# A change to a kernel

A Trainium2 kernel in Tile. Each change is traced through the code before it is run; then its result is given, and at the end why.

## The inputs

From the reference program:

~~~python
D_MODEL = 1024
BATCH = 1
SEQ = 256
DEPTH = 2
N_HEADS = 16
HEAD_DIM = D_MODEL // N_HEADS
ROPE_DIM = HEAD_DIM // 4
ROPE_THETA = 500000.0
ATTN_SCALE = HEAD_DIM ** -0.5
DILATED_PAIRS = ((128, 1), (512, 4), (2048, 16))
N_DIL = len(DILATED_PAIRS)
BAND_BLOCK = 128
MOBA_BLOCK = 256
MOBA_TOPK = 3
MOBA_QCHUNK = 128
D_FF = 2816
CONV_WIDTH = 3
RMS_EPS = 1e-6
N_LAYERS_A = (DEPTH + 1) // 2
N_LAYERS_B = DEPTH // 2
kernel_name = "hybrid_dilated_moba_convffn"
_drawn_inputs = setup_inputs
def setup_inputs(seed: int = 0) -> dict:
    key = jax.random.key(seed)
    ks = jax.random.split(key, 16)
    hd_all = N_HEADS * HEAD_DIM
    def w(k, shape, fan_in):
        return jax.random.normal(k, shape, jnp.float32) * fan_in ** -0.5
    def gain(k, shape):
        return 1.0 + 0.1 * jax.random.normal(k, shape, jnp.float32)
    return {
        'x': jax.random.normal(ks[0], (BATCH, SEQ, D_MODEL), jnp.float32),
        'attn_norm': gain(ks[1], (DEPTH, D_MODEL)),
        'a_w_qkv': w(ks[2], (N_LAYERS_A, D_MODEL, 3 * N_DIL * hd_all), D_MODEL),
        'a_q_norm': gain(ks[3], (N_LAYERS_A, N_DIL, HEAD_DIM)),
        'a_k_norm': gain(ks[4], (N_LAYERS_A, N_DIL, HEAD_DIM)),
        'a_w_o': w(ks[5], (N_LAYERS_A, hd_all, D_MODEL), hd_all),
        'b_w_qkv': w(ks[6], (N_LAYERS_B, D_MODEL, 3 * hd_all), D_MODEL),
        'b_q_norm': gain(ks[7], (N_LAYERS_B, HEAD_DIM)),
        'b_k_norm': gain(ks[8], (N_LAYERS_B, HEAD_DIM)),
        'b_w_o': w(ks[9], (N_LAYERS_B, hd_all, D_MODEL), hd_all),
        'ffn_norm': gain(ks[10], (DEPTH, D_MODEL)),
        'ffn_w_up': w(ks[11], (DEPTH, D_MODEL, 2 * D_FF), D_MODEL),
        'ffn_conv_w': w(ks[12], (DEPTH, CONV_WIDTH, 2 * D_FF), CONV_WIDTH),
        'ffn_conv_b': 0.01 * jax.random.normal(ks[13], (DEPTH, 2 * D_FF), jnp.float32),
        'ffn_w_down': w(ks[14], (DEPTH, D_FF, D_MODEL), D_FF),
    }
def setup_inputs(seed=0):
    import zlib
    import numpy as np
    out = dict(_drawn_inputs(seed))
    spreads = {}
    factors = {'a_q_norm': 2.836,
     'a_k_norm': 2.823,
     'b_q_norm': 3.488,
     'b_k_norm': 3.897,
     'ffn_conv_b': 5.261}
    for name, (base, spread) in spreads.items():
        noise = np.random.default_rng([zlib.crc32(name.encode()), seed]).standard_normal(out[name].shape)
        drawn = base * np.exp(spread * noise) if base else spread * noise
        out[name] = __import__('jax').numpy.asarray(drawn.astype(out[name].dtype))
    for name, factor in factors.items():
        out[name] = (out[name] * factor).astype(out[name].dtype)
    return out
~~~

## The kernel

This version passes the check below. Parts that the changes do not touch are left out, as marked.

~~~python
from contextlib import ExitStack
import numpy as np
import concourse.bass as bass
import concourse.tile as tile
from concourse import mybir
from concourse.masks import make_identity
from concourse._compat import with_exitstack
F32 = mybir.dt.float32
F32R = mybir.dt.float32r
I32 = mybir.dt.int32
AF = mybir.ActivationFunctionType
ALU = mybir.AluOpType
AX = mybir.AxisListType
P = 128
D = 1024
S = 256
NH = 16
HD = 64
NG = 3
DFF = 2816
NFB = DFF // P
PK = 8 + 128 + 128 + 2 * 8 * NFB
EPS = 1e-6
HS = 4
SW = HS * HD
NSEC = NH // HS
NEG = -1.0e30
PAIRS = ((128, 1), (512, 4), (2048, 16))
RAW, WB, QB, TB, AHEAD = 6, 8, 5, 6, 5
WARM, GN = 8, 16
LATE = 12
PUMPS = (0, 0, 0, 1, 1, 1, 1, 1, 1, 1, 1, 1, 1, 0, 1, 1)
PART_TURNS = 80
PART = {"step_C": 0, "step_A": 1, "step_T": 2, "transpose": 3}, {"step_A": 0, "step_C": 1}
PLANS = (14, 24), (14, 20), (16, 24)
LATER = (0, 1), (2, 3)
C_TURN = (34, 30, 33)
V_TURN = {3: (0, 2), 1: (0, 3)}
OUT_UNITS = ((0, 0), (0, 1), (1, 0), (1, 1), (0, 2), (1, 2), (0, 3), (1, 3))
OUT_ORDER = (((1, (0, 0), (0, 1)), (1, (1, 0), (1, 1), (0, 2)), (2, (0, 3)), (0, (1, 2)), (1, (0, 4)), (0, (0, 5)), (0, (0, 6)),
              (0, (0, 7)), (0, (1, 3)), (1, (1, 4)), (1, (1, 5)), (0, (1, 6)), (0, (1, 7))),
             ((1, (0, 0)), (1, (0, 1)), (1, (0, 2)), (1, (0, 3)), (1, (1, 0)), (1, (0, 4)), (1, (0, 5)), (1, (0, 6)), (1, (0, 7)), (1, (1, 1)),
              (1, (1, 2)), (1, (1, 3)), (1, (1, 4)), (1, (1, 5)), (0, (1, 6)), (0, (1, 7))))
def r32(ap):
    return ap.bitcast(F32)
class Stream:
    def __init__(self, nc, pool, srcs):
        self.nc, self.pool, self.srcs = nc, pool, srcs
        self.raw, self.parts = [], []
        self.taken = self.free = self.done = 0
        self.gone = set()
    def load(self, n=RAW):
        while len(self.raw) < min(len(self.srcs), self.done + n):
            src = self.srcs[len(self.raw)]
            t = self.pool.tile(list(src.shape), F32, name="raw", bufs=RAW)
            if len(src.shape) > 3 and src.shape[2] > 1:
                for i in range(src.shape[1]):
                    self.nc.sync.dma_start(t[:, i], src[:, i])
            else:
                self.nc.sync.dma_start(t, src)
            self.raw.append(t)
    def half(self, k):
        i, h = divmod(k, 2)
        raw = self.raw[i]
        if h == 0:
            self.parts.append([self.pool.tile(list(raw.shape), F32R, name=n, bufs=WB) for n in ("whi", "wlo")])
        hi, lo = self.parts[i]
        if i == 0:
            self.nc.scalar.activation(hi[:, h, 0], raw[:, h, 0], AF.Copy)
            self.nc.vector.tensor_copy(hi[:, h, 1], raw[:, h, 1])
        else:
            self.nc.scalar.activation(hi[:, h], raw[:, h], AF.Copy)
        self.nc.vector.tensor_sub(lo[:, h], raw[:, h], r32(hi[:, h]))
        if h == 1:
            self.done += 1
            self.load()
    def start(self, n=1):
        for _ in range(n):
            if len(self.parts) < min(len(self.srcs), self.free + WB):
                raw = self.raw[len(self.parts)]
                hi = self.pool.tile(list(raw.shape), F32R, name="whi", bufs=WB)
                lo = self.pool.tile(list(raw.shape), F32R, name="wlo", bufs=WB)
                self.nc.scalar.activation(hi, raw, AF.Copy)
                self.parts.append((hi, lo))
    def finish(self, n=WB, end=None):
        while self.done < (len(self.parts) if end is None else end) and n > 0:
            n -= 1
            hi, lo = self.parts[self.done]
            self.nc.vector.tensor_sub(lo, self.raw[self.done], r32(hi))
            self.done += 1
            self.load()
    def pump(self, n=1):
        self.start(n)
        self.finish()
    def take(self, n):
        while len(self.parts) < self.taken + n:
            k = len(self.parts)
            self.pump()
            assert len(self.parts) > k
        self.taken += n
        self.finish(self.taken - self.done)
        return [(i, *self.parts[i]) for i in range(self.taken - n, self.taken)]
    def release(self, *units):
        self.gone.update(u[0] for u in units)
        while self.free in self.gone:
            self.free += 1
@with_exitstack
def trunk_kernel(ctx, tc, x, a_w_qkv, a_w_o, b_w_qkv, b_w_o, ffn_norm, ffn_w_up, ffn_w_down, pack, mask_a, mask_b,
                 x_t, out):
    nc = tc.nc
    cp = ctx.enter_context(tc.tile_pool(name="cp", bufs=1))
    wp = ctx.enter_context(tc.tile_pool(name="wp", bufs=1))
    bp = ctx.enter_context(tc.tile_pool(name="bp", bufs=1))
    sp = ctx.enter_context(tc.tile_pool(name="sp", bufs=1))
    ps = ctx.enter_context(tc.tile_pool(name="ps", bufs=1, space=bass.MemoryType.PSUM))
    ctx.enter_context(tc.manual_schedule())
    def qkv_cols(w, k0, nk, c0, n, stride):
        row = w.shape[1]
        return bass.AP(tensor=w.tensor, offset=w.offset + k0 * P * row + c0,
                       ap=[[row, P], [P * row, nk], [stride, n], [1, SW]])
    def qkv_units(w, ng):
        h3 = ng * NH * HD
        for sec in range(NSEC):
            opening = ng == 3 and sec == 0
            if opening:
                yield from (bass.AP(tensor=w.tensor, offset=w.offset + k * P * w.shape[1],
# ... lines 127 to 137 left out
    def out_units(w):
        wv = w.rearrange("(k p) n -> p k n", p=P)
        for n, u in OUT_UNITS:
            yield wv[:, 2 * u:2 * u + 2, n * 512:(n + 1) * 512]
    NPAIR = NFB // 2
    NT = 3
    def downs_after(f, j, e):
        bs = (2 * f - 4, 2 * f - 3)
        if not e or f not in range(2, NPAIR - NT + 2):
            return ()
        return bs[j:j + 1] if f > 2 else bs if j else ()
# ... lines 149 to 161 left out
    ws = Stream(nc, wp, [u for l, (q, ng, o) in enumerate(((a_w_qkv[0], NG, a_w_o[0]), (b_w_qkv[0], 1, b_w_o[0])))
                         for it in (qkv_units(q, ng), out_units(o), ffn_units(l)) for u in it])
    now = [0]
    first, pre, mid, post = {}, {}, {}, {}
    def at(table, dt, fn, *args):
        table.setdefault(now[0] + dt, []).append((fn, args))
    def turn(fn, pump=2, crowded=False):
        t = now[0]
        end = len(ws.parts) if t >= LATE else None
        n = min(pump, 1 if len(ws.parts) - ws.taken >= AHEAD else 2)
        if not crowded:
            ws.start(n)
        for f, a in first.pop(t, ()):
            f(*a)
        ws.finish(1, end)
        for f, a in pre.pop(t, ()):
            f(*a)
        if crowded:
            ws.start(n)
        ws.finish(end=end)
        if fn is not None:
            fn()
        late = post.pop(t, [])
        order = PART[t >= PART_TURNS]
        late.sort(key=lambda fa: order.get(fa[0].__name__, len(order)))
        for f, a in late:
            f(*a)
        now[0] += 1
    xg = cp.tile([P, GN + 2 * D], F32, name="xr")
    gn = xg[:, 0:GN].rearrange("p (l k) -> p l k", l=2)
    xr = xg[:, GN:].rearrange("p (c n) -> p c n", c=2)
    x_T = xg[:, GN:].rearrange("p (k t) -> p k t", t=S)
    def warm_table(func):
        nc.scalar.activation(sp.tile([P, 1], F32, name="wt", bufs=1), ones, func)
    def gain_row(l):
        g = cp.tile([P, D], F32, name="gain", bufs=1)
        nc.gpsimd.dma_start(g, ffn_norm[l:l + 1, :].to_broadcast([P, D]))
        return g
    def load_T(k, nk):
        cols = slice(GN + k * S if k else 0, GN + (k + nk) * S)
        nc.sync.dma_start(xg[:, cols], x_t[:, cols])
    load_T(0, 1)
    plain = bp.tile([P, 512], F32, name="qk", bufs=5)
    nc.vector.memset(plain[:, 0:P], 1.0)
    warm = ps.tile([P, 512], F32, name="S", bufs=4)
    for i in range(WARM):
        nc.tensor.matmul(warm[:, 0:P], plain[:, 0:P], plain[:, 0:P], start=True, stop=True)
    ident = cp.tile([P, P], F32, name="ident")
    make_identity(nc, ident)
    ones = cp.tile([P, 1], F32, name="ones")
    nc.gpsimd.memset(ones, 1.0)
    mhalf = cp.tile([P, 2 * HS], F32, name="mhalf")
# ... lines 214 to 218 left out
    pk = cp.tile([P, PK], F32, name="pk")
    nc.sync.dma_start(pk[:, 0:264], pack[:, 0:264])
    mA = cp.tile([P, 768], F32, name="mA")
    mB = cp.tile([P, 384], F32, name="mB")
# ... lines 223 to 226 left out
    CG = cp.tile([P, 2, 4, 2, 16], F32, name="CG")
    SG = cp.tile([P, 2, 4, 2, 16], F32, name="SG")
    gqk = cp.tile([P, 4], F32, name="gqk")
    def gain_tables(l, eng):
        tab, m0, m1 = ((tabs[0], 0, 6), (tabs[1], 6, 8))[l]
        for c in range(2):
            n = m1 - m0
            g = gbf[:, m0:m1]
            o = CG[:, c].rearrange("p g j d -> p (g j) d")[:, m0:m1]
            eng.tensor_mul(o, tab[:, c, 0:1, :].to_broadcast([P, n, 16]), g)
            o = SG[:, c].rearrange("p g j d -> p (g j) d")[:, m0:m1]
            eng.tensor_mul(o[:, :, 0:8], tab[:, c, 1:2, 0:8].to_broadcast([P, n, 8]), g[:, :, 8:16])
            eng.tensor_mul(o[:, :, 8:16], tab[:, c, 1:2, 8:16].to_broadcast([P, n, 8]), g[:, :, 0:8])
    def key_gains():
        nc.gpsimd.tensor_mul(gqk, gcol[:, 0, :], gcol[:, 1, :])
        nc.gpsimd.tensor_scalar(gqk, gqk, HD ** -0.5, None, op0=ALU.mult)
        nc.gpsimd.memset(gqk[0:16, :], HD ** -0.5)
        nc.gpsimd.memset(gqk[64:80, :], HD ** -0.5)
    def rsqrt_pool(ssq, scale, eps, keep=None, eng=nc.gpsimd):
        n = ssq.shape[-1]
        v = sp.tile([P, 2 * HS], F32, name="rs_v", bufs=2)[:, 0:n]
        eng.tensor_scalar(v, ssq, scale, eps, op0=ALU.mult, op1=ALU.add)
        y = sp.tile([P, 2 * HS], F32, name="rs_y", bufs=4)[:, 0:n] if keep is None else keep
        nc.gpsimd.tensor_tensor(y, v, mhalf[:, 0:n], op=ALU.pow)
        return y
    class Norm:
        def __init__(self, dst, c):
            self.dst, self.c = dst, c
            self.acc = sp.tile([P, 2], F32, name="nacc", bufs=2)
        def square(self, h):
            junk = sp.tile([P, 512], F32, name="sq", bufs=2)
            nc.scalar.activation(junk, xr[:, self.c, h * 512:(h + 1) * 512], AF.Square,
                                 accum_out=self.acc[:, h:h + 1])
        def flip(self, src, name="acc", bufs=3):
            t = ps.tile([P, 512], F32, name=name, bufs=bufs)
            for k in range(4):
                nc.tensor.transpose(t[:, k * P:(k + 1) * P], src[:, k * P:(k + 1) * P], ident)
            return t
    class FullNorm(Norm):
        def __init__(self, dst, c, gain):
            super().__init__(dst, c)
            self.gain = gain
        def scale(self):
            ssq = sp.tile([P, 1], F32, name="rn_s", bufs=4)
            nc.gpsimd.tensor_add(ssq, self.acc[:, 0:1], self.acc[:, 1:2])
            r = rsqrt_pool(ssq, 1.0 / D, EPS, sp.tile([P, 1], F32, name="rn_r", bufs=4))
            self.xn = []
            for h in range(2):
                xn = bp.tile([P, 512], F32, name="qk", bufs=5)
                sl = slice(h * 512, (h + 1) * 512)
                nc.vector.scalar_tensor_tensor(xn, xr[:, self.c, sl], r, self.gain[:, sl], op0=ALU.mult, op1=ALU.mult)
                self.xn.append(xn)
        def transpose(self, h):
            split_T(self.dst, h * 4, 4, self.c, self.flip(self.xn[h]))
    class LateNorm(Norm):
        def __init__(self, dst, c, gain):
            super().__init__(dst, c)
            self.gain = gain
        def scale(self):
            self.ssq = sp.tile([P, 1], F32, name="rn_s", bufs=4)
            nc.gpsimd.tensor_add(self.ssq, self.acc[:, 0:1], self.acc[:, 1:2])
            self.offset()
            self.factor()
        def offset(self):
            self.eps = sp.tile([P, 1], F32, name="rn_e", bufs=4)
            nc.gpsimd.tensor_scalar(self.eps, self.ssq, EPS / D, EPS * EPS, op0=ALU.mult, op1=ALU.add)
        def factor(self):
            self.r = rsqrt_pool(self.ssq, 1.0 / D, EPS, sp.tile([P, 1], F32, name="rn_r", bufs=4))
        def transpose(self, h):
            xg = bp.tile([P, 512], F32, name="qk", bufs=5)
            t = self.flip(xr[:, self.c, h * 512:(h + 1) * 512], "S", 4)
            g = self.gain[:, h * 4:h * 4 + 4, None].to_broadcast([P, 4, P])
            nc.vector.tensor_mul(xg.rearrange("p (k t) -> p k t", t=P), t.rearrange("p (k t) -> p k t", t=P), g)
            split_T(self.dst, h * 4, 4, self.c, xg)
    class FirstNorm:
        def __init__(self, dst, gain):
            self.dst, self.gain, self.sq = dst, gain, []
            self.ssq, self.e = (sp.tile([P, 2], F32, name=n, bufs=1) for n in ("rn_s2", "rn_e2"))
        def split(self, k):
            hi, lo, g = self.dst[:, k, 0], self.dst[:, k, 1], self.gain[:, k:k + 1]
            nc.scalar.activation(hi, x_T[:, k], AF.Copy, scale=g)
            nc.vector.scalar_tensor_tensor(lo, x_T[:, k], g, r32(hi), op0=ALU.mult, op1=ALU.subtract)
        def square(self, k):
            sq = bp.tile([P, 2, S], F32, name="qk", bufs=5)
            nc.scalar.activation(sq, x_T[:, k:k + 2], AF.Square)
            self.sq.append(sq)
            if k % 4:
                a, b = self.sq[-2:]
                nc.vector.tensor_add(a, a, b)
                if k == 6:
                    nc.vector.tensor_add(self.sq[0], self.sq[0], a)
        def fold(self):
            nc.vector.tensor_add(self.sq[0][:, 0], self.sq[0][:, 0], self.sq[0][:, 1])
        def sums(self):
            acc = ps.tile([P, 512], F32, name="S", bufs=4)
            for c in range(2):
                nc.tensor.matmul(acc[:, c:c + 1], self.sq[0][:, 0, c * P:(c + 1) * P], ones, start=True, stop=True)
            nc.scalar.activation(self.ssq, acc[:, 0:2], AF.Copy)
            nc.gpsimd.tensor_scalar(self.e, self.ssq, EPS / D, EPS * EPS, op0=ALU.mult, op1=ALU.add)
        def factors(self):
            self.rt = rsqrt_pool(self.ssq, 1.0 / D, EPS, sp.tile([P, 2], F32, name="rn_r2", bufs=1))
        def of(self, c):
            return FirstChunk(self, c)
    class FirstChunk:
        def __init__(self, both, c):
            self.both, self.c = both, c
            self.eps = both.e[:, c:c + 1]
        @property
        def r(self):
            return self.both.rt[:, self.c:self.c + 1]
    def split_T(dst, k0, nk, c, src_ps, spread=False):
        if spread:
            d = dst[:, k0:k0 + nk].rearrange("p k j (i a c) -> p j c k a i", a=2, c=2)[:, :, c]
            hi, lo = d[:, 0], d[:, 1]
            s = src_ps[:, 0:nk * P].rearrange("p (k a i) -> p k a i", a=2, i=64)
        else:
            cs = slice(c * P, (c + 1) * P)
            hi, lo = dst[:, k0:k0 + nk, 0, cs], dst[:, k0:k0 + nk, 1, cs]
            s = src_ps[:, 0:nk * P].rearrange("p (k t) -> p k t", t=P)
        nc.scalar.activation(hi, s, AF.Copy)
        nc.vector.tensor_sub(lo, s, r32(hi))
    def new_T():
        return cp.tile([P, 8, 2, S], F32R, name="xT", bufs=2)
    def new_acc():
        return ps.tile([P, 512], F32, name="acc", bufs=3)
    def mm3(acc, T, k, c, hi, lo, first, last):
        cs = slice(c * P, (c + 1) * P)
        nc.tensor.matmul(acc, T[:, k, 0, cs], hi, start=first, stop=False)
        nc.tensor.matmul(acc, T[:, k, 1, cs], hi, start=False, stop=False)
        nc.tensor.matmul(acc, T[:, k, 0, cs], lo, start=False, stop=last)
    def attention(xT, norms, ng, g0, mask):
        dil = ng == 3
        moff = 3 * P if dil else P
        aT = new_T()
        def product(done, bank=None):
            box = {}
            def part(c, u):
                def go():
                    if c == 0:
                        box[u] = ws.take(2)
                    if u == 0:
                        box["acc", c] = new_acc() if bank is None or c else ps.tile([P, 512], F32, name=bank, bufs=4)
                    for i, (_, hi, lo) in enumerate(box[u]):
                        if i == 1:
                            for f, a in mid.pop(now[0], ()):
                                f(*a)
                        for kk in range(2):
# ... lines 374 to 381 left out
            for c in range(2):
                for u in (0, 2):
                    yield part(c, u)
        def opening(dones):
            accs = []
            def part(k):
                def go():
                    if k == 0:
                        accs.extend([new_acc(), new_acc()] if g == 0 else
                                    [new_acc(), ps.tile([P, 512], F32, name="O", bufs=1)] for g in range(2))
                    unit, = ws.take(1)
                    for g in range(2):
                        if g == 1:
                            for f, a in mid.pop(now[0], ()):
                                f(*a)
                        hi, lo = (w[:, g].rearrange("p j n -> p (j n)") for w in unit[1:])
                        for i, w in ((0, hi), (1, hi), (0, lo)):
                            for c in range(2):
                                nc.tensor.matmul(accs[g][c], xT[:, k, i, c * P:(c + 1) * P], w,
                                                 start=(k == 0 and i == 0 and w is hi), stop=(k == 7 and w is lo))
                    ws.release(unit)
                    if k == 7:
# ... lines 404 to 407 left out
            for k in range(8):
                yield part(k)
        def qk_block(sec, g, res, rq):
            res.append(None)
            def done(c, acc, late=None):
                qk = bp.tile([P, 512], F32, name="qk", bufs=5)
                if late is None:
                    squares(acc, c, qk)
                nc.scalar.activation(qk, acc, AF.Copy)
                if late is not None:
                    at(post, late, squares, qk, c, qk)
            def squares(src, c, qk):
                sq = sp.tile([P, 512], F32, name="sq", bufs=2)
                nc.scalar.activation(sq, src, AF.Square)
                at(first, 1, head_sums, c, qk, sq)
            def head_sums(c, qk, sq):
                ssq = sp.tile([P, 8], F32, name="qssq", bufs=2)
                nc.vector.tensor_reduce(ssq, sq.rearrange("p (h d) -> p h d", d=HD), axis=AX.X, op=ALU.add)
                t4 = qk.rearrange("p (j h d) -> p j h d", j=2, d=HD)
                ra = sp.tile([P, 2, HS, 16], F32, name="ra", bufs=1)
                rb = sp.tile([P, 2, HS, 16], F32, name="rb", bufs=1)
                cg = CG[:, c, g0 + g]
                sg = SG[:, c, g0 + g]
                nc.vector.tensor_mul(ra, t4[:, :, :, 0:16], cg[:, :, None, :].to_broadcast([P, 2, HS, 16]))
                rs = rsqrt_pool(ssq, 1.0 / HD, norms[c].eps, eng=nc.vector)
                for lo_, hi_ in ((0, 8), (8, 0)):
                    nc.vector.tensor_mul(rb[:, :, :, lo_:lo_ + 8], t4[:, :, :, hi_:hi_ + 8],
                                         sg[:, :, None, lo_:lo_ + 8].to_broadcast([P, 2, HS, 8]))
                nc.vector.tensor_add(t4[:, :, :, 0:16], ra, rb)
                at(first, 1, factors, c, qk, rs)
            def factors(c, qk, rs):
                h0 = 0 if dil else HS
                if not dil:
                    rq[c] = rs
                t3 = qk.rearrange("p (h d) -> p h d", d=HD)[:, h0:]
                nc.vector.tensor_mul(t3, t3, rs[:, h0:, None].to_broadcast([P, 8 - h0, HD]))
                at(post, 2 if dil and sec == 0 else 1, transpose, c, qk)
            def transpose(c, qk):
                if c == 0:
                    if dil and g > 0:
                        res[g] = [bp.tile([P, 2, 2, P], F32R, name="t0", bufs=TB) for _ in range(2)]
                    elif dil:
                        res[g] = [bp.tile([P, 2, 2, S], F32R, name="kT", bufs=QB) for _ in range(2)]
                    else:
                        res[g] = (bp.tile([P, 2, 2, P], F32R, name="t0", bufs=TB),
                                  bp.tile([P, 2, 2, P], F32R, name="t0", bufs=TB),
                                  bp.tile([P, 2, 2, S], F32R, name="kT", bufs=QB))
                tp = ps.tile([P, 512], F32, name="S", bufs=4) if dil and sec == 0 and g < 2 else new_acc()
                for i in range(4):
                    nc.tensor.transpose(tp[:, i * P:(i + 1) * P], qk[:, i * P:(i + 1) * P], ident)
                q = tp[:, 0:2 * P].rearrange("p (r t) -> p r t", r=2)
                k = tp[:, 2 * P:4 * P].rearrange("p (r t) -> p r t", r=2)
                gk = gqk[:, g0 + g:g0 + g + 1]
                cs = slice(c * P, (c + 1) * P)
                copies, subs = [], []
                def plain(t0):
                    copies.extend(((r32(t0[:, 0]), q, 1.0), (r32(t0[:, 1]), k, gk)))
                def split(hi, lo, src, scale):
                    copies.append((hi, src, 1.0 if scale is None else scale))
                    subs.append((hi, lo, src, scale))
                if dil and g > 0:
                    plain(res[g][c])
                elif dil:
                    qT, kT = res[g]
                    split(kT[:, :, 0, cs], kT[:, :, 1, cs], k, gk)
                    split(qT[:, 0, :, cs], qT[:, 1, :, cs], q, None)
                else:
                    t0, q1, kT = res[g]
                    split(kT[:, :, 0, cs], kT[:, :, 1, cs], k, gk)
                    if c == 0:
                        plain(t0)
                    else:
                        split(q1[:, 0], q1[:, 1], q, None)
                for o, src, scale in copies:
                    nc.scalar.activation(o, src, AF.Copy, scale=scale)
                at(first, 1, second_parts, subs)
            def second_parts(subs):
                for hi, lo, src, scale in subs:
                    if scale is None:
                        nc.vector.tensor_sub(lo, src, r32(hi))
                    else:
                        nc.vector.scalar_tensor_tensor(lo, src, scale, r32(hi), op0=ALU.mult, op1=ALU.subtract)
            return done
        def new_v():
            return bp.tile([P, 2, SW], F32, name="v2", bufs=4)
        def v_first(res):
            def done(c, acc):
                rt = norms[c].r
                t = res[c][1] if res[c] else new_v()
                res[c] = [bp.tile([P, SW], F32, name="v1", bufs=4), t]
                nc.scalar.activation(res[c][0], acc[:, 0:SW], AF.Copy, scale=rt)
                for a in range(2):
                    r = slice(a * 64, (a + 1) * 64)
                    nc.scalar.activation(t[r, a], acc[r, SW:2 * SW], AF.Copy, scale=rt[r])
            yield from product(done)
        def v_last(both):
            def done(c, acc):
                rt = norms[c].r
                if not dil:
                    t = new_v()
                    nc.scalar.activation(t, acc.rearrange("p (s n) -> p s n", s=2), AF.Copy, scale=rt)
                for i, res in enumerate(both):
                    if not dil:
                        res[c] = [t[:, i]]
                        continue
                    if not res[c]:
                        res[c] = [None, new_v()]
                    t = res[c][1]
                    for a in range(2):
                        r = slice(a * 64, (a + 1) * 64)
                        nc.scalar.activation(t[64 - a * 64:128 - a * 64, a], acc[r, i * SW:(i + 1) * SW], AF.Copy,
                                             scale=rt[r])
            yield from product(done)
        O, weights, starts = {}, {}, []
        def step_A(sec, c, heads, qkT, v, rq):
            n = 3 * P if dil else (c + 1) * P
            cs = slice(c * P, (c + 1) * P)
            banks = [ps.tile([P, 512], F32, name="S", bufs=4) for _ in range(len(heads) if dil else 2)]
            place = [(banks[i], 0) if dil else (banks[i % 2], i // 2 * n) for i in range(len(heads))]
            todo = [(s2, o, slice(h % 2 * HD, h % 2 * HD + HD), h // 2) for (s2, o), h in zip(place, heads)]
            pairs = [todo[i:i + 2] for i in range(0, len(heads), 2)]
            for two in pairs:
                if not dil and c == 0:
                    t0 = qkT[0][0]
                    for s2, o, rows, pr in two:
                        nc.tensor.matmul(s2[:, o:o + n], r32(t0[rows, 0, pr]), r32(t0[rows, 1, pr]),
                                         start=True, stop=True)
                    continue
                q, kT = (qkT[0][0][:, :, :, cs], qkT[0][1]) if dil else qkT[0][1:]
# ... lines 537 to 540 left out
            for two in pairs if dil else ():
                for a in range(2):
                    r = slice(a * 64, (a + 1) * 64)
                    for j in range(2):
                        t = qkT[1 + (a + j) % 2][c]
                        for s2, o, rows, pr in two:
                            oj = o + S + j * 64
                            nc.tensor.matmul(s2[r, oj:oj + 64], r32(t[rows, 0, pr, r]), r32(t[rows, 1, pr, r]),
                                             start=True, stop=True)
            if dil:
                sm, st = [], []
                for i in (0, 2):
                    at(pre if i and sec < NSEC - 1 else first, 1, step_E, c, heads, rq, place, n, slice(i, i + 2), sm, st)
                at(first, 2, step_R, heads, sm, st, n)
                at(post, 2 if sec == NSEC - 1 else 4, step_T, sec, c, heads, v, sm, n)
                return
            for d, i, k in ((1, 0, 2), (3, 2, 2)) if c else ((0, 0, 4),):
                sm, st = [], []
                at(first, d + 1, step_E, c, heads[i:i + k], rq, place[i:i + k], n, slice(0, k), sm, st)
                at(first, d + 2, step_R, heads[i:i + k], sm, st, n)
                at(post, d + (3 if sec == NSEC - 1 else 2), step_T, sec, c, heads[i:i + k], v, sm, n)
        def step_E(c, heads, rq, place, n, part, sm, st):
            if not st:
                st.extend(sp.tile([P, 4], F32, name=t, bufs=2) for t in ("den", "mx", "nbias"))
            den, mx, nb_ = st
            t = bp.tile([P, 768], F32, name="sm", bufs=2)
            these = range(len(heads))[part]
            sm.extend(t[:, i * n:(i + 1) * n] for i in range(len(these)))
            for i in these:
                s2, o = place[i]
                nc.vector.tensor_tensor_reduce(
                    out=sm[i], in0=s2[:, o:o + n], in1=mask[:, c * moff:c * moff + n],
                    op0=ALU.add, op1=ALU.max, scale=1.0, scalar=-3.0e38, accum_out=mx[:, i:i + 1])
            if dil:
                nc.vector.tensor_scalar_mul(nb_[:, part], mx[:, part], -1.0)
            else:
                f = rq[c][:, heads[these[0]]:heads[these[-1]] + 1]
                nc.vector.scalar_tensor_tensor(nb_[:, part], mx[:, part], -1.0, f, op0=ALU.mult, op1=ALU.mult)
            for i in these:
                nc.scalar.activation(sm[i], sm[i], AF.Exp, bias=nb_[:, i:i + 1],
                                     scale=1.0 if dil else rq[c][:, heads[i]:heads[i] + 1], accum_out=den[:, i:i + 1])
        def step_R(heads, sm, st, n):
            den = st[0]
            rd = sp.tile([P, 4], F32, name="rd", bufs=2)
            nc.vector.reciprocal(rd[:, 0:len(heads)], den[:, 0:len(heads)])
            for i in range(len(heads)):
                nc.vector.tensor_scalar(sm[i], sm[i], rd[:, i:i + 1], None, op0=ALU.mult)
        def step_T(sec, c, heads, v, sm, n):
            tot = n * len(heads)
            Tp = [ps.tile([P, 512], F32, name="S", bufs=4) for _ in range((tot + 511) // 512)]
            for b in range(tot // P):
                o = b % 4 * P
                i = b * P % n
                nc.tensor.transpose(Tp[b // 4][:, o:o + P], sm[b * P // n][:, i:i + P], ident)
            at(pre, 1, step_V, sec, c, heads, v, Tp, tot)
        def step_V(sec, c, heads, v, Tp, tot):
            pT = [bp.tile([P, 768], F32, name="pT", bufs=4) for _ in range((tot + 767) // 768)]
            cuts = sorted({*range(0, tot, 512), *range(0, tot, 768)}) + [tot]
            for o, e in zip(cuts, cuts[1:]):
                nc.scalar.activation(pT[o // 768][:, o % 768:o % 768 + e - o], Tp[o // 512][:, o % 512:o % 512 + e - o], AF.Copy)
            whole = sec < NSEC - 1
            key = sec if whole else (sec, c)
            held = weights.pop(key, []) + [(c, heads, pT, v)]
            if heads[-1] < HS - 1 and (whole or not dil) or whole and c == 0:
                weights[key] = held
            else:
                at(post, starts[sec] + C_TURN[sec] - now[0] if whole and dil else 1, step_C, sec, held)
        def step_C(sec, held):
            for c, heads, pT, v in held:
                if heads[0] == 0:
                    both = c and O.get((sec, 0)) is not None and held[0][0] == 0
                    O[sec, c] = O[sec, 0] if both else ps.tile([P, 2, S], F32, name="O", bufs=1)
                nblk = 3 if dil else c + 1
                for i in range(0, len(heads), 2):
                    blocks = [(b, slice(0, P), v[b][0]) for b in range(2 if dil else nblk)]
                    if dil:
                        blocks[1:1] = [(2, slice(a * 64, a * 64 + 64), v[c][1][:, a]) for a in range(2)]
                    for n, (b, q, vb) in enumerate(blocks):
                        for j, h in enumerate(heads[i:i + 2]):
                            o, p = h // 2 * P, ((i + j) * nblk + b) * P % 768
                            t = pT[((i + j) * nblk + b) * P // 768]
                            nc.tensor.matmul(O[sec, c][j * HD:(j + 1) * HD, c, o + q.start:o + q.stop],
                                             vb[:, h * HD:(h + 1) * HD], t[:, p + q.start:p + q.stop],
                                             start=(n == 0), stop=(n == len(blocks) - 1))
                if heads[-1] == HS - 1:
                    at(first, 1, split_T, aT, sec * 2, 2, c, O[sec, c][:, c], dil)
        if dil:
            plan, odd, begin = ([(s, c, (0, 1, 2, 3)) for c, s in enumerate(p)] for p in PLANS)
            last = [(13, 0, (0, 1, 2, 3)), (16, 1, (0, 1, 2, 3))]
        else:
            plan, odd, begin, last = ([(s, c, (0, 1, 2, 3)) for c in range(2)] for s in (7, 7, 8, 7))
        pumps = PUMPS if dil else (2, 0, 0, 2, 1, 2)
        vs = [[None, None] for _ in range(NSEC)]
        for sec in range(NSEC):
            qk, v, rq = [], vs[sec], {}
            starts.append(now[0])
            for s, c, heads in last if sec == NSEC - 1 else begin if sec == 0 else odd if sec % 2 else plan:
                at(post, s, step_A, sec, c, heads, qk, v, rq)
            dones = [qk_block(sec, g, qk, rq) for g in range(ng)]
            if dil and sec == 0:
                gens = [opening(dones), product(dones[2], "S")]
            else:
                gens = [product(d) for d in dones]
            gens += [v_first(v)] if dil else []
            gens += [v_last(vs[sec // 2 * 2:sec // 2 * 2 + 2])] if sec in V_TURN[ng] else []
            fns = [fn for gen in gens for fn in gen]
            if sec == 0:
                fns[0:5] = [fns[i] for i in (range(5) if dil else (0, 1, 4, 2, 3))]
            for i, fn in enumerate(fns):
                turn(fn, pumps[i] if sec == 0 and i < len(pumps) else 2, dil and sec == NSEC - 1 and i > 12)
        return aT
    def out_proj(l, aT, dst):
        gain = gain_row(l)
        acc, units = {}, {}
        norms = [FullNorm(dst, c, gain) for c in range(2)]
        def piece(*idx):
            def go():
                for c, i in idx:
# ... lines 659 to 662 left out
                    if u == 0:
                        acc[c, n] = ps.tile([P, 512], F32, name="S" if c and n else "acc", bufs=4 if c and n else 3)
                    for kk in range(2):
                        k = 2 * u + kk
                        mm3(acc[c, n], aT, k, c, hi[:, kk], lo[:, kk], k == 0, k == 7)
                    if c == 1:
                        ws.release(units[n, u])
                    if u == 3:
# ... lines 671 to 673 left out
                        if n == 1:
                            norms[c].scale()
                            if c == 0:
                                at(post, 3, norms[c].transpose, 0)
                                at(post, 3, norms[c].transpose, 1)
            return go
        for pump, *idx in OUT_ORDER[l]:
            turn(piece(*idx), pump, l == 0)
        at(mid, 1, norms[1].transpose, 0)
        at(post, 1, norms[1].transpose, 1)
    def ffn(xT, l, end):
        cw = cwT[l]
        dacc = []
        acts, dw = {}, {}
        st0 = [{"acc": ps.tile([P, 512], F32, name="S", bufs=4)} for _ in range(2)]
        box = {}
        def first_up(c, i):
            def go():
# ... lines 692 to 695 left out
                for k in range(4 * i, 4 * i + 4):
                    if k % 4 == 2:
                        for f, a in mid.pop(now[0], ()):
                            f(*a)
                    _, hi, lo = box[i][k // 2 % 2]
# ... lines 701 to 704 left out
                if i == 1:
                    u = bp.tile([P, 512], F32, name="qk", bufs=5)
                    nc.scalar.activation(u, box["acc"], AF.Copy)
                    at(post, 1, flip, c, u)
            return go
        def flip(c, u):
            for j in range(2):
                for e in range(2):
                    o = e * S + c * P
                    nc.tensor.transpose(st0[j]["acc"][:, o:o + P], u[:, j * S + e * P:j * S + e * P + P], ident)
            if c == 1:
                for j in range(2):
                    st0[j]["t"] = bp.tile([P, 512], F32, name="qk", bufs=5)
                    at(pre, 1 + 2 * j, conv, 0, j, st0[j])
        banks = [0]
        def up(f, j, e, st):
            def go():
                unit, = ws.take(1)
                if e == 0:
                    st["t"] = bp.tile([P, 512], F32, name="qk", bufs=5)
                    st["acc"] = bp.tile([P, 768], F32, name="sm", bufs=2)[:, 0:512]
                banks[0] += 1
                acc = ps.tile([P, 512], F32, name="O", bufs=1) if banks[0] % 4 == 2 else new_acc()
                _, hi, lo = unit
                for k in range(8):
                    nc.tensor.matmul(acc, hi[:, k], xT[:, k].rearrange("p j t -> p (j t)"),
                                     start=(k == 0), stop=False)
                for k in range(8):
                    nc.tensor.matmul(acc[:, S:2 * S], lo[:, k], xT[:, k, 0], start=False, stop=(k == 7))
                ws.release(unit)
                at(first, 1, join, e, acc, st)
                if e == 1:
                    at(first if f == NPAIR - 1 and j else pre, 1, conv, f, j, st)
            return go
        def join(e, acc, st):
            small = bp.tile([P, 768], F32, name="pT", bufs=4)[:, 0:S]
            nc.scalar.activation(small, acc[:, S:2 * S], AF.Copy)
            nc.vector.tensor_add(st["acc"][:, e * S:(e + 1) * S], acc[:, 0:S], small)
        def conv(f, j, st):
            t = st["t"]
            us = [st["acc"][:, e * S:(e + 1) * S] for e in range(2)]
            ts = [t[:, e * S:(e + 1) * S] for e in range(2)]
            bs = [j * NFB + 2 * f + e for e in range(2)]
# ... lines 748 to 753 left out
            if j == 0:
                at(first, 1, nc.scalar.activation, t, t, AF.Silu)
                acts[f] = t
            else:
                g = acts[f]
                nc.vector.tensor_mul(g, g, t)
                acts[f] = bp.tile([P, 2, 512], F32R, name="kT", bufs=QB)
                at(first, 1, parts_of, acts[f], g)
        def parts_of(ah, g):
            nc.scalar.activation(ah[:, 0], g, AF.Copy)
            at(first, 1, nc.vector.tensor_sub, ah[:, 1], g, r32(ah[:, 0]))
        PAUSE = (1, 1, 1, NFB - 3)
        def down(b, c, ns=(0, 1), piece=None):
            f, e = divmod(b, 2)
            cs = slice(e * S + c * P, e * S + (c + 1) * P)
            if not dacc:
                dacc.extend([ps.tile([P, 512], F32, name="S", bufs=4) for _ in range(2)] for _ in range(2))
# ... lines 771 to 780 left out
        def downs(b):
            def go():
                for c in range(2):
                    down(b, c)
            return go
# ... lines 786 to 796 left out
        def tail(c, bs, ns):
            def go():
                for b in bs:
                    down(b, c, ns)
                if bs[-1] == NFB - 1:
                    for n in ns:
                        end(c, n, dacc[c][n])
            return go
        def rest_of(n):
            sl = slice(n * 512, (n + 1) * 512)
            nc.vector.tensor_add(xr[:, 1, sl], dacc[1][n], xr[:, 1, sl])
        def last(bs, n):
            def go():
                for c0, o in ((n * 512, ps.tile([P, 512], F32, name="O", bufs=1)), (n * 512 + S, new_acc())):
                    for b in bs:
                        down(b, 1, (), (o[:, 0:S], slice(c0, c0 + S), b == bs[0], b == bs[-1]))
                    end(1, n, o[:, 0:S], c0)
                ws.release(*(dw[b] for b in bs))
            return go
# ... lines 816 to 826 left out
    def ready(n):
        for h in range(2):
            n.transpose(h)
    nc.scalar.activation(sp.tile([P, 512], F32, name="sq", bufs=2)[:, 0:P], ident, AF.Copy)
# ... lines 831 to 846 left out
    aT = attention(xT, norms, NG, 0, mA)
# ... lines 848 to 853 left out
    def end0(c, n, acc):
        sl = xr[:, c, n * 512:(n + 1) * 512]
        nc.vector.tensor_add(sl, acc, sl)
        norms2[c].square(n)
        if n == 1:
            norms2[c].scale()
            if c == 0:
                at(post, 1, ready, norms2[0])
# ... lines 862 to 864 left out
    aT = attention(xT2, norms2, 1, 3, mB)
    xT = new_T()
    out_proj(1, aT, xT)
    def end1(c, n, acc, c0=None):
        c0 = n * 512 if c0 is None else c0
        sl = slice(c0, c0 + acc.shape[-1])
        nc.vector.tensor_add(xr[:, c, sl], acc, xr[:, c, sl])
        nc.sync.dma_start(out[0, c * P:(c + 1) * P, sl], xr[:, c, sl])
    ffn(xT, 1, end1)
_INS = ["x", "a_w_qkv", "a_w_o", "b_w_qkv", "b_w_o", "ffn_norm", "ffn_w_up", "ffn_w_down"]
def _transposed(x, norm):
    return np.concatenate([_gains(norm), x[0][_classes()].reshape(S, 8, P).transpose(2, 1, 0).reshape(P, 8 * S)], 1)
def _gains(norm):
    return norm.reshape(-1, P).T
def _rope():
    f = np.float32
    inv = f(500000.0) ** (-np.arange(0, 16, 2, dtype=f) / f(16))
    ang = np.arange(S, dtype=f)[:, None] * inv.astype(f)[None, :]
    cos, sin = np.cos(ang).astype(f), np.sin(ang).astype(f)
    return np.stack([np.concatenate([cos, cos], 1), np.concatenate([-sin, sin], 1)], 1)
def _pack(a_q_norm, a_k_norm, b_q_norm, b_k_norm, ffn_conv_w, ffn_conv_b):
    g = np.stack([np.concatenate([a_q_norm[0], b_q_norm]), np.concatenate([a_k_norm[0], b_k_norm])])
    col = np.tile(g.transpose(2, 0, 1).reshape(HD, 8), (2, 1))
    rope = _rope().reshape(S, 32)
    tab = [r.reshape(2, P, 32).transpose(1, 0, 2).reshape(P, 64) for r in (rope[_classes()], rope)]
    rows = np.broadcast_to(g[:, :, 0:16].transpose(1, 0, 2).reshape(1, 128), (P, 128))
    taps = np.concatenate([ffn_conv_w, ffn_conv_b[:, None]], 1).reshape(2, 4 * 2 * NFB, P)
    return np.concatenate([col, *tab, rows, taps[0].T, taps[1].T], 1)
def _classes():
    return np.concatenate([np.arange(r, S, 4) for r in (0, 2, 1, 3)])
def _constants():
# ... lines 896 to 902 left out
    for c in range(2):
        q = o[c * P:(c + 1) * P]
        mask_a.append(ms[0][q][:, o])
        A, B = q[:64], q[64:]
# ... lines 907 to 911 left out
def kernel(**inputs):
# ... lines 913 to 915 left out
    arrays, args = {}, []
# ... lines 917 to 919 left out
    for name in _INS + list(more):
        a = np.ascontiguousarray(more[name] if name in more else inputs[name])
        arrays[f"in_{name}_dram"] = a
        args.append(nc.dram_tensor(f"in_{name}_dram", a.shape, mybir.dt.from_np(a.dtype), kind="ExternalInput").ap())
    args.append(nc.dram_tensor("out_0_dram", (1, S, D), F32, kind="ExternalOutput").ap())
# ... lines 925 to 929 left out
~~~

## The check

Each version is built for the chip and then run in the instruction-level simulator with its race detector on. The run must end, and the outputs must be finite and agree with the reference within bounds. A version can fail by a data race, a semaphore race, a deadlock, NaN or inf, wrong values, a read of memory that it has not written, or a refusal by the build. The simulator fills memory that was never written with NaN and refuses most reads of bytes that still belong to an earlier tile. Tile gives a tile its slot at its first write; tiles of one tag take their slots in the order in which the code first writes them, while other ready work may be reordered; a deadlock over slots is found when the kernel is built.

## Change 1, to the kernel above

~~~diff
--- before.py
+++ after.py
@@ -39,8 +39,8 @@
 OUT_UNITS = ((0, 0), (0, 1), (1, 0), (1, 1), (0, 2), (1, 2), (0, 3), (1, 3))
 OUT_ORDER = (((1, (0, 0), (0, 1)), (1, (1, 0), (1, 1), (0, 2)), (2, (0, 3)), (0, (1, 2)), (1, (0, 4)), (0, (0, 5)), (0, (0, 6)),
               (0, (0, 7)), (0, (1, 3)), (1, (1, 4)), (1, (1, 5)), (0, (1, 6)), (0, (1, 7))),
-             ((1, (0, 0)), (1, (0, 1)), (1, (0, 2)), (1, (0, 3)), (1, (1, 0)), (1, (0, 4)), (1, (0, 5)), (1, (0, 6)), (1, (0, 7)), (1, (1, 1)),
-              (1, (1, 2)), (1, (1, 3)), (1, (1, 4)), (1, (1, 5)), (0, (1, 6)), (0, (1, 7))))
+             ((1, (0, 0)), (1, (0, 1)), (1, (0, 2)), (1, (0, 3)), (1, (1, 0)), (1, (0, 4)), (1, (0, 5)), (1, (1, 1)), (1, (1, 2)), (1, (1, 3)),
+              (1, (0, 6)), (1, (0, 7)), (1, (1, 4)), (1, (1, 5)), (0, (1, 6)), (0, (1, 7))))
 def r32(ap):
     return ap.bitcast(F32)
 class Stream:
@@ -182,8 +182,8 @@
         if fn is not None:
             fn()
         late = post.pop(t, [])
-        order = PART[t >= PART_TURNS]
-        late.sort(key=lambda fa: order.get(fa[0].__name__, len(order)))
+        part = PART[t >= PART_TURNS]
+        late.sort(key=lambda fa: part.get(fa[0].__name__, len(part)))
         for f, a in late:
             f(*a)
         now[0] += 1
@@ -334,7 +334,7 @@
         @property
         def r(self):
             return self.both.rt[:, self.c:self.c + 1]
-    def split_T(dst, k0, nk, c, src_ps, spread=False):
+    def split_T(dst, k0, nk, c, src_ps, spread=False, later=None):
         if spread:
             d = dst[:, k0:k0 + nk].rearrange("p k j (i a c) -> p j c k a i", a=2, c=2)[:, :, c]
             hi, lo = d[:, 0], d[:, 1]
@@ -344,7 +344,10 @@
             hi, lo = dst[:, k0:k0 + nk, 0, cs], dst[:, k0:k0 + nk, 1, cs]
             s = src_ps[:, 0:nk * P].rearrange("p (k t) -> p k t", t=P)
         nc.scalar.activation(hi, s, AF.Copy)
-        nc.vector.tensor_sub(lo, s, r32(hi))
+        if later is None:
+            nc.vector.tensor_sub(lo, s, r32(hi))
+        else:
+            at(first, later, nc.vector.tensor_sub, lo, s, r32(hi))
     def new_T():
         return cp.tile([P, 8, 2, S], F32R, name="xT", bufs=2)
     def new_acc():
@@ -554,11 +557,13 @@
                 at(first, 2, step_R, heads, sm, st, n)
                 at(post, 2 if sec == NSEC - 1 else 4, step_T, sec, c, heads, v, sm, n)
                 return
-            for d, i, k in ((1, 0, 2), (3, 2, 2)) if c else ((0, 0, 4),):
-                sm, st = [], []
-                at(first, d + 1, step_E, c, heads[i:i + k], rq, place[i:i + k], n, slice(0, k), sm, st)
-                at(first, d + 2, step_R, heads[i:i + k], sm, st, n)
-                at(post, d + (3 if sec == NSEC - 1 else 2), step_T, sec, c, heads[i:i + k], v, sm, n)
+            end = sec == NSEC - 1
+            steps = [(d, slice(i, i + k), [], []) for d, i, k in (((0, 0, 2), (1 if end else 2, 2, 2)) if c else ((0, 0, 4),))]
+            for d, hs, sm, st in steps:
+                at(first, d + 1, step_E, c, heads[hs], rq, place[hs], n, slice(0, len(heads[hs])), sm, st)
+            for d, hs, sm, st in steps:
+                at(first, d + 2, step_R, heads[hs], sm, st, n)
+                at(post, d + (3 if end else 2), step_T, sec, c, heads[hs], v, sm, n)
         def step_E(c, heads, rq, place, n, part, sm, st):
             if not st:
                 st.extend(sp.tile([P, 4], F32, name=t, bufs=2) for t in ("den", "mx", "nbias"))
@@ -592,19 +597,20 @@
                 o = b % 4 * P
                 i = b * P % n
                 nc.tensor.transpose(Tp[b // 4][:, o:o + P], sm[b * P // n][:, i:i + P], ident)
-            at(pre, 1, step_V, sec, c, heads, v, Tp, tot)
-        def step_V(sec, c, heads, v, Tp, tot):
+            early = not dil and sec < 2 and c and heads[-1] == HS - 1
+            at(first if early else pre, 1, step_V, sec, c, heads, v, Tp, tot, early)
+        def step_V(sec, c, heads, v, Tp, tot, early):
             pT = [bp.tile([P, 768], F32, name="pT", bufs=4) for _ in range((tot + 767) // 768)]
             cuts = sorted({*range(0, tot, 512), *range(0, tot, 768)}) + [tot]
             for o, e in zip(cuts, cuts[1:]):
                 nc.scalar.activation(pT[o // 768][:, o % 768:o % 768 + e - o], Tp[o // 512][:, o % 512:o % 512 + e - o], AF.Copy)
-            whole = sec < NSEC - 1
+            whole = sec < NSEC - 1 or not dil
             key = sec if whole else (sec, c)
             held = weights.pop(key, []) + [(c, heads, pT, v)]
-            if heads[-1] < HS - 1 and (whole or not dil) or whole and c == 0:
+            if heads[-1] < HS - 1 and whole or whole and c == 0:
                 weights[key] = held
             else:
-                at(post, starts[sec] + C_TURN[sec] - now[0] if whole and dil else 1, step_C, sec, held)
+                at(post, starts[sec] + C_TURN[sec] - now[0] if whole and dil else 0 if early else 1, step_C, sec, held)
         def step_C(sec, held):
             for c, heads, pT, v in held:
                 if heads[0] == 0:
@@ -623,18 +629,21 @@
                                              vb[:, h * HD:(h + 1) * HD], t[:, p + q.start:p + q.stop],
                                              start=(n == 0), stop=(n == len(blocks) - 1))
                 if heads[-1] == HS - 1:
-                    at(first, 1, split_T, aT, sec * 2, 2, c, O[sec, c][:, c], dil)
+                    if dil:
+                        at(first, 1, split_T, aT, sec * 2, 2, c, O[sec, c][:, c], True)
+                    else:
+                        first.setdefault(now[0] + 1, []).insert(c, (split_T, (aT, sec * 2, 2, c, O[sec, c][:, c], False, 0)))
         if dil:
             plan, odd, begin = ([(s, c, (0, 1, 2, 3)) for c, s in enumerate(p)] for p in PLANS)
             last = [(13, 0, (0, 1, 2, 3)), (16, 1, (0, 1, 2, 3))]
         else:
-            plan, odd, begin, last = ([(s, c, (0, 1, 2, 3)) for c in range(2)] for s in (7, 7, 8, 7))
+            plan, odd, last = ([(s, 0, (0, 1, 2, 3)), (s + d, 1, (0, 1, 2, 3))] for s, d in ((6, 2), (5, 2), (7, 3)))
         pumps = PUMPS if dil else (2, 0, 0, 2, 1, 2)
         vs = [[None, None] for _ in range(NSEC)]
         for sec in range(NSEC):
             qk, v, rq = [], vs[sec], {}
             starts.append(now[0])
-            for s, c, heads in last if sec == NSEC - 1 else begin if sec == 0 else odd if sec % 2 else plan:
+            for s, c, heads in last if sec == NSEC - 1 else begin if dil and sec == 0 else odd if sec % 2 else plan:
                 at(post, s, step_A, sec, c, heads, qk, v, rq)
             dones = [qk_block(sec, g, qk, rq) for g in range(ng)]
             if dil and sec == 0:
~~~

### Trace

1. The diff in order.
 - `OUT_ORDER[1]`: c=0 units 6 and 7 move behind c=1 units 1, 2, 3; tags "acc" and "S".
 - `turn`: local `order` renamed `part`.
 - `split_T`: new `later`; the `lo` subtraction may be put in table `first`.
 - `step_A`, layer B: new turn offsets for E, R and T; tags "sm", "den", "S".
 - `step_T`/`step_V`: flag `early`; `whole` becomes true for section 3 of layer B; tags "pT" and "O".
 - `step_C`: for layer B, `split_T` is inserted at index `c` in `first` with `later=0`; it touches aT.
 - Plans: `plan`, `odd`, `last` for layer B are (6, 8), (5, 7), (7, 10); `begin` is used only when `dil`.

2. Turn numbers, layer B counted from its own start. `product` yields 4 parts, and `v_last` adds 4 in sections 0 and 3. The sections therefore start at 0, 8, 12, 16 and `out_proj` at 24. Layer A alone takes 20+16+20+16 = 72 turns and its `out_proj` 13, so layer B is past `PART_TURNS = 80` and uses `PART[1]`. The rename has no reader outside `turn`.

3. Is `begin` read when unbound? `begin if dil and sec == 0` is not evaluated with `dil` false. The unpacking gets three lists for three names. Closed.

4. Do q and k exist at the new step_A turns? The call of `done` is in the left-out lines of `part`; taking it at u == 2, c=0 is done at turn 1 of a section, head_sums runs at 2, factors at 3, transpose in post 4, second_parts in first 5. For c=1 it is 3, 4, 5, 6, 7, and one later in section 0 by the (0, 1, 4, 2, 3) order. Step_A c=0 at 5, 6 or 7 reads only `t0`, written in post 4. Step_A c=1 runs in post 7 of section 1 at the earliest, after second_parts in first 7; in section 0 it is post 8 after first 8. The operands have writers before their reads.

5. Absolute schedule. Step_A is at 6, 8 | 13, 15 | 18, 20 | 23, 26. For "sm" (2 slots) the E-to-T spans are 7-8, 9-10, 11-12, 14-15, 16-17, 18-19, 19-20, 21-22, 23-24, 24-26, 27-29, 28-30. At most two overlap (18-19 with 19-20, 23-24 with 24-26, 27-29 with 28-30). "den", "mx" and "nbias" with two slots see the same or shorter spans. No slot cycle arises here.

6. "S" has four banks. In post 8, step_A c=1 holds 2 and step_T c=0 takes 1, the banks of turn 6 having been read at 7. In post 15 the count is 2+1, in post 20 it is 2+1, and in post 22 it is 2+1. In post 26 it is 2+1. `out_proj` first takes "S" for `acc[1, 1]` at turn 32, when E28 has freed both banks of step_A 26 and step_V has read the Tp banks at 30 and 31. Within four.

7. Does `at(post, 0, step_C)` run? `early` step_V runs from `first`, during turn t, and `post.pop(t, [])` comes later in the same turn, after `fn()`. So the entry is seen. Section 0: V in first 13, C in post 13. Section 1: V in first 20, C in post 20. Section 2: T in post 24, V in pre 25, C in post 26. Section 3: V at 27, 30 and 31, C in post 32. With `whole` true, key `sec` collects c=0, then c=1 heads (0,1), then (2,3), and the last one calls step_C with all three. "pT" needs 3 of its 4 slots per section. "O" is one tile per section, shared by both c through `both`.

8. Does aT arrive before out_proj? split_T for the sections is in first 14, 21, 27, 33. Units with u=2 start at turn 29 (`(0, 4)`) and with u=3 at turn 34 (`(0, 6)`). The `hi` halves are in time. "acc": `acc[0,0]`, `acc[0,1]`, `acc[1,0]` are the three slots, and the c=0 flips come in post 38, after turns 34 and 35 drain the c=0 accumulators. No shortage in the printed lines; some of `piece` is left out.

9. The `lo` half. Step_C in post 13 inserts `(split_T, (aT, sec * 2, 2, c, O[sec, c][:, c], False, 0))` in `first[14]`, with `later = 0`. Turn 14 runs `for f, a in first.pop(t, ()): f(*a)`. The pop takes the list for key 14 out of the dictionary once, before the loop starts. Inside, split_T issues the ScalarE copy to `hi`, then, as `later is None` is false, calls `at(first, later, nc.vector.tensor_sub, lo, s, r32(hi))`. Question: does anything run that entry in this turn or later?

10. `at` does `table.setdefault(now[0] + dt, []).append(...)`. `now[0]` is still 14, since `now[0] += 1` is the last line of `turn`. Key 14 is no longer in `first`, so `setdefault` makes a fresh list that is not the one being iterated. After the loop, `turn` pops `pre` and `post` but never `first` again. The next turn pops `first[15]`. The entry under 14 is thus stranded. This differs from step 7, where the table being filled is popped afterwards. The same happens in turns 21, 27 and 33, for both c: eight `tensor_sub` instructions are never issued. `turn` is printed whole, and it has no drain of leftover keys.

11. Who else writes those bytes? `aT = new_T()` gives a fresh [P, 8, 2, S] tile of tag "xT". Layer B writes it only through split_T with `spread` False: `hi` is index 0 and `lo` index 1 of the third dimension. `lo` has no other writer in the printed code.

12. Who reads them? `mm3` in turn 24, first piece `(0, 0)`, has `nc.tensor.matmul(acc, T[:, k, 1, cs], hi, start=False, stop=False)` with T = aT, k = 0. That is aT[:, 0, 1, 0:128], which this tile never wrote. The "xT" slots have been used by earlier tiles, so the bytes hold another tile's data or are unowned. The read is refused before any sum could be compared; a NaN or wrong value would be the outcome only without that refusal.

13. Layer A passes `True` for spread and leaves `later` at None, so its subtraction is issued at once. The other callers (FullNorm, LateNorm) keep the default as well. The fault is confined to layer B's attention output.

14. Weighing: plans, slots, banks and the regrouping of section 3 all close. The stranded subtraction is certain on every schedule, because it is decided while the kernel is traced. The forecast is a read of never-written aT low parts at the first layer-B `out_proj` matmul that takes index 1.

Verdict before the run: it reads memory that it has not written, or goes out of bounds (chance of passing: 3 in 100).

### Result

The version read memory that it had not written, or went out of bounds.

~~~text
RuntimeError: Attempt to read data for sbuf tensor xT_5076 (id: 886) accessed memory that's potentially conflicting with
  - xT_2933 (line 352, id: 528)
~~~

## Trying a fix

Steps 10 and 12 found it: the stranded low halves leave layer B's aT, likely xT_5076 (id 886), partly unwritten, so reading it meets bytes still belonging to xT_2933 (id 528). The deferred subtraction needs a table popped after `first` in the same turn; `pre` is one.

~~~diff
--- before.py
+++ after.py
@@ -348,5 +348,5 @@
             nc.vector.tensor_sub(lo, s, r32(hi))
         else:
-            at(first, later, nc.vector.tensor_sub, lo, s, r32(hi))
+            at(pre, later, nc.vector.tensor_sub, lo, s, r32(hi))
     def new_T():
         return cp.tile([P, 8, 2, S], F32R, name="xT", bufs=2)
~~~

`turn` pops `pre` after `first` and before `fn`, so the subtractions run in turns 14, 21, 27 and 33, ahead of their reads in turns 24, 25, 29 and 34. The section's "O" tile is read slightly later but still before the next step_C, in posts 20, 26 and 32. No tile is added. The remaining risk is a second fault hidden in the new turn plan or in left-out lines of `piece`; the recounted slots fit. Chance of passing: 90 in 100.

The patched version passed the check.

The run confirms that the low halves are written before their reads; the patched version was not run on a chip. The patch cures the fault: `turn` issues the subtractions from `pre`, after both `hi` copies and before `fn`. The new plans, the regrouping and the `early` path stay. It gives up the subtractions' place in `first`: they now follow that turn's `ws.finish(1, end)`. The printed lines show no second place to mend.

## Why change 1 failed

A callback that files work at offset zero into a table whose list the current turn has already popped files it under a spent key. Here the rule comes from `first.pop(t, ())` in `turn` and the `setdefault` in `at`. Before the change `split_T` issued `tensor_sub` at once, beside its copy, so no table could lose it.

On a chip the operand would be wrong too (not run): without the refusal, the matmul would add stale low parts to the product.

The trace in hindsight. Steps 9 and 10 decided it and hold. Step 12 left open whether the bytes were another tile's or unowned; the message settled it for another tile's. The message names the tensors but not the instruction, so the first `out_proj` read stays the likely one.

The turn of `done` in step 4 and part of the "acc" count in step 8 rested on left-out lines. The patched version keeps the new plans, the `early` path and the "S", "sm" and "pT" counts, and it passed, so those closures hold under this check.

To carry over. When a callback run from a turn table files more work at offset zero, check whether the table that it files into was already popped for that turn; `post` filled from `first` still runs, `first` filled from `first` does not. Then look for the reader of the bytes that the lost call should have written.
